# Transformer layer: two gated feed-forward blocks, self-attention with gating, and cross-attention

A Trainium2 kernel in Tile, and a series of changes to it. Each change is traced through the code, then its result is given.

The kernel runs one layer over 544 tokens held feature-major: `D` is the fp32 residual in eight [128, 544] tiles, and `XH` and `XL` are its float32r high and low parts. Weights stream through the `raw` slots, are split into `whi` and `wlo`, and each product is three matmuls summed in PSUM. In the feed-forward blocks the tiles in `SEVEN` use a seven-product scheme on two token halves of 272 columns, with operand combinations "t1" to "t4" built from `D`; the hidden tiles live in the `H` and `ft` slots and the down products are summed into the residual piece by piece. The scalar engine does activations and high parts, the vector engine low parts and sums, and GpSimd a share of the elementwise work. Semaphore waits come from tracked reads and writes of each tile, `turn` adds an issue order per engine, and `tail` holds work that is put off into the next step.

## The inputs

The reference program's inputs, by name, type and shape:

~~~text
x_prompt: float32 [1, 512, 1024]
x_sample: float32 [1, 32, 1024]
cache_k: float32 [1, 1, 1024, 4, 2, 64]
cache_v: float32 [1, 1, 1024, 4, 128]
cache_mem_k: float32 [1, 1, 256, 4, 256]
cache_mem_v: float32 [1, 1, 256, 4, 256]
mem_prompt: float32 [1, 256, 1024]
ffn1_w_gu: float32 [1, 1024, 5632]
ffn1_w_down: float32 [1, 2816, 1024]
ln1_g: float32 [1, 1024]
ln1_b: float32 [1, 1024]
w_in: float32 [1, 1024, 2560]
lambda_q1: float32 [1, 64]
lambda_k1: float32 [1, 64]
lambda_q2: float32 [1, 64]
lambda_k2: float32 [1, 64]
subln_g: float32 [1, 128]
gmlp_ln_g: float32 [1, 512]
gmlp_ln_b: float32 [1, 512]
gmlp_ws: float32 [1, 4, 128, 128]
gmlp_bs: float32 [1, 4, 128]
w_out: float32 [1, 1024, 1024]
ln2_g: float32 [1, 1024]
ln2_b: float32 [1, 1024]
cross_wq: float32 [1, 1024, 1024]
cross_wk: float32 [1, 1024, 1024]
cross_wv: float32 [1, 1024, 1024]
cross_wo: float32 [1, 1024, 1024]
ln3_g: float32 [1, 1024]
ln3_b: float32 [1, 1024]
ffn2_w_gu: float32 [1, 1024, 5632]
ffn2_w_down: float32 [1, 2816, 1024]
ln4_g: float32 [1, 1024]
ln4_b: float32 [1, 1024]
~~~

## The kernel

This version passes the check below. Parts that the changes do not touch are left out, as marked.

~~~python
import itertools
import math
from contextlib import ExitStack
import concourse.bass as bass
import concourse.tile as tile
from concourse import mybir
from concourse.masks import make_identity
from concourse._compat import with_exitstack
F32 = mybir.dt.float32
F32R = mybir.dt.float32r
I32 = mybir.dt.int32
AF = mybir.ActivationFunctionType
ALU = mybir.AluOpType
AX = mybir.AxisListType
P = 128
D_MODEL = 1024
NK = 8
NP_TOK = 512
NS_TOK = 32
T = NP_TOK + NS_TOK
HALF = 272
HALVES = ((0, HALF), (HALF, T))
TOK_TILES = ((0, 128), (128, 128), (256, 128), (384, 128), (512, 32))
PIECES = {
    "ffn1": ((0, 2), (2, 8), (8, 14), (14, 22)),
    "ffn2": ((0, 2), (2, 8), (8, 14), (14, 22)),
}
HEADS = 4
HD = 64
PAST = 1024
NMEM = 256
ALPHA = 2.0 ** 0.25
LAM_INIT = 0.2
F32_MAX = 3.4e38
EPS = 1e-5
SLOPES = [2.0 ** (-2 * (h + 1)) for h in range(HEADS)]
CH = 1024
FIRST = 512
SEVEN = {"ffn1": range(2, 22), "ffn2": range(4, 22)}
SEVEN_DOWN = {"ffn1": ((2, 8), (8, 14)), "ffn2": ((2, 8), (8, 14))}
EARLY = 2
POOL_LN = (7,)
POOL_LAST = (6, 7)
POOL_W = {
    "ck": (1, 2),
    "cmk": (1,),
    "cmv": (0, 1),
# ... lines 48 to 59 left out
POOL_W = [(k, i) for k, l in POOL_W.items() for i in l] + ["k", "mv", "v"]
GM_TAG = "scp"
SAMPLE_TAGS = ('pt', 'scp', 'acc', 'po')
ATT_TAG = "pt"
WOUT_K = (1, 4, 5, 7, 6, 0, 3, 2)
MID_ORDER = (
# ... lines 66 to 69 left out
MID_WEIGHTS = {"v1": (("v", 2), ("v", 3)), "g1": (("gv", 2), ("gv", 3))}
# ... lines 71 to 77 left out
CROSS_ORDER = (
# ... lines 79 to 81 left out
CROSS_WEIGHTS = {"t": (("cmk", 0), ("cmk", 1)), "p": (("cmv", 0), ("cmv", 1))}
for _i in range(8):
    CROSS_WEIGHTS[f"k{_i}"] = (("wk", _i),)
    CROSS_WEIGHTS[f"q{_i}"] = CROSS_WEIGHTS[f"c{_i}"] = (("wq", _i),)
for _i in range(2):
    CROSS_WEIGHTS[f"v{_i}"] = tuple(("wv", 4 * _i + j) for j in range(4))
def ffn_steps(tag):
    steps, m = [], 0
    for lo, hi in PIECES[tag]:
        while m < hi + EARLY * (lo == 0) or m < SEVEN[tag][0] + EARLY:
            n = 4 if tag == "ffn2" and m == 0 else 1
            steps.append((range(m, m + n),))
            m += n
        steps.append((lo, hi))
        if (lo, hi) in SEVEN_DOWN[tag]:
            steps.insert(-1, (range(m, m + 1),))
            m += 1
    return steps
def stream_order():
    order = []
    def folded(entries):
        order.extend(entries + entries[:4])
    def ffn(tag):
        for step in ffn_steps(tag):
            if len(step) == 1:
                gu = [(tag + s, m) for m in step[0] for s in "gu"]
                if len(step[0]) > 1:
                    folded(gu)
                else:
                    order.extend(gu)
            else:
                down = [(tag + "d", *step, m) for m in range(NK)]
                if step == PIECES[tag][-1]:
                    folded(down)
                else:
                    order.extend(down)
    ffn("ffn1")
    first = [("q", 0), ("k", 0), ("q", 1), ("k", 1)]
    order.extend(first + [("v", 0), ("v", 1), ("gv", 0), ("gv", 1)] + first)
    for step in MID_ORDER:
        order.extend(MID_WEIGHTS.get(step, ()))
    folded([("wout", m) for m in range(NK)])
    order.extend(("mem", i) for i in range(2))
    for step in CROSS_ORDER:
        order.extend(CROSS_WEIGHTS.get(step, ()))
    folded([("wo", m) for m in range(NK)])
    ffn("ffn2")
    return order
def by_seven(e):
    if e[0].endswith("d"):
        return e[1:3] in SEVEN_DOWN[e[0][:4]]
    return e[0][:4] in SEVEN and e[0][4:] in ("g", "u") and e[1] in SEVEN[e[0][:4]]
def second_of_seven(e):
    return by_seven(e) and (e[3] % 2 == 1 if e[0].endswith("d") else e[0][4] == "u")
def stream_size(e):
    return (e[2] - e[1]) * P if e[0].endswith("d") else CH
@with_exitstack
def layer_kernel(ctx, tc, d):
    nc = tc.nc
    V, S, G, PE, DMA = nc.vector, nc.scalar, nc.gpsimd, nc.tensor, nc.sync
    cnt = [0]
    def nm(s):
        cnt[0] += 1
        return f"{s}_{cnt[0]}"
    gp = ctx.enter_context(tc.tile_pool(name="gp", bufs=1))
    wp = ctx.enter_context(tc.tile_pool(name="wp", bufs=1))
    acc_pool = ctx.enter_context(tc.tile_pool(name="accp", bufs=2, space=bass.MemoryType.PSUM))
    aux_pool = ctx.enter_context(tc.tile_pool(name="auxp", bufs=2, space=bass.MemoryType.PSUM))
    def acc():
        return acc_pool.tile([P, 2, 512], F32, tag="acc", name=nm("acc"))
    def aux(tag):
        return aux_pool.tile([P, 512], F32, tag=tag, name=nm(tag), bufs=1)
    def scp():
        return aux_pool.tile([P, 512], F32, tag="scp", name=nm("scp"))
    def t1(dt=F32):
        return gp.tile([P, HALF], dt, tag="t1", name=nm("t1"), bufs=3)
    def lnt(tag, bufs, dt=F32):
        return gp.tile([P, HALF], dt, tag=tag, name=nm(tag), bufs=bufs)
    def tiny(w=8, dt=F32, tag="tiny"):
        return gp.tile([P, w], dt, tag=tag, name=nm(tag), bufs=16)
# ... lines 162 to 169 left out
    def pool_if(key):
        return G if key in POOL_W else V
    def copy_if(key, out, in_):
        if key in POOL_W:
            S.activation(out, in_, AF.Copy)
        else:
            V.tensor_copy(out, in_)
    def on_pool(i):
        return order[i] in POOL_W
    def parts(i, n):
        return [slice(0, FIRST), slice(FIRST, n)] if i == 0 else [slice(0, n)]
    def emit_raw(upto):
        while state["raw"] < min(upto, len(order)):
# ... lines 183 to 189 left out
            t = wp.tile([P, CH], F32, tag="raw", name=nm("raw"), bufs=3)
# ... lines 191 to 196 left out
    def split_w(src, n, eng):
        hi = wp.tile([P, CH], F32R, tag="whi", name=nm("whi"), bufs=4)
        lo = wp.tile([P, CH], F32R, tag="wlo", name=nm("wlo"), bufs=4)
        S.activation(hi[:, :n], src, AF.Copy)
        eng.tensor_tensor(out=lo[:, :n], in0=src, in1=hi[:, :n].bitcast(F32), op=ALU.subtract)
        return hi, lo
    def load_sums(i, up):
# ... lines 204 to 207 left out
        s31 = fp.tile([P, CH], F32, tag="s31", name=nm("s31"), bufs=2)[:, :n]
        a22 = fp.tile([P, CH], F32, tag="a22", name=nm("a22"), bufs=1)[:, :n]
# ... lines 210 to 214 left out
    class Seven:
        def __init__(self, g, u):
            (self.s31, self.a22), self.w, self.done = u, {}, set()
            self.n = self.a22.shape[1] // 2
            self.g = g[:, : 2 * self.n]
        def step(self, f):
# ... lines 221 to 234 left out
            if f == "D":
                hi, lo = (fp.tile([P, FIRST], F32R, tag=t, name=nm(t), bufs=1)[:, :n] for t in ("whi4", "wlo4"))
            else:
                hi, lo = (wp.tile([P, CH], F32R, tag=t, name=nm(t), bufs=4)[:, : 2 * n] for t in ("whi", "wlo"))
# ... lines 239 to 245 left out
        def all(self):
            for f in ("sums", "A", "B", "C"):
                self.step(f)
            return self
    turns = {}
    def turn(ins, last=None):
        e = ins.ins.engine
        if not state.get("turns"):
            return ins
        if e in turns:
            tc.add_manual_dep(
                ins.ins, turns[e].ins.name,
                mybir.DependencyInfo(mybir.DependencyClass.NoSync, mybir.DependencyReason.DATA), reason="turn",
            )
        turns[e] = last or ins
        return ins
    def emit_split(upto):
        while state["split"] < min(upto, len(order)):
# ... lines 264 to 274 left out
            else:
                hi = wp.tile([P, CH], F32R, tag="whi", name=nm("whi"), bufs=4)
                lo = wp.tile([P, CH], F32R, tag="wlo", name=nm("wlo"), bufs=4)
# ... lines 278 to 285 left out
    def chunks(key, n=1, ahead=1):
        i = state["next"]
        assert order[i][0] == key, (order[i], key)
        state["next"] = i + n
        emit_raw(i + n + 2)
        emit_split(i + n + ahead)
        return [split.pop(j) for j in range(i, i + n)]
    def seven():
        i = state["next"]
        assert by_seven(order[i]) and by_seven(order[i + 1])
        state["next"] = i + 2
        emit_raw(i + 4)
        emit_split(i + 3)
        return split.pop(i).all(), split.get(i + 2)
    def mm3(ps, cols, wh, wl, xh, xl, first, last):
        for p_, (a, b) in zip(ps, cols):
            PE.matmul(p_, lhsT=wh, rhs=xh[:, a:b], start=first, stop=False)
        for p_, (a, b) in zip(ps, cols):
            PE.matmul(p_, lhsT=wh, rhs=xl[:, a:b], start=False, stop=False)
        for p_, (a, b) in zip(ps, cols):
            PE.matmul(p_, lhsT=wl, rhs=xh[:, a:b], start=False, stop=last)
    def proj(ps, cols, ch, xh, xl, nk, ko=None):
        wh, wl = ch
        for i, k in enumerate(ko or range(nk)):
            ks = slice(k * P, (k + 1) * P)
            mm3(ps, cols, wh[:, ks], wl[:, ks], xh[k], xl[k], i == 0, i == nk - 1)
    def const(shape, dt=F32, name=None):
        return gp.tile(shape, dt, name=nm(name or "const"))
    lnp = const([P, 64], name="lnp")
    XH = [gp.tile([P, T], F32R, name=nm("xh")) for _ in range(NK)]
    XL = [gp.tile([P, T], F32R, name=nm("xl")) for _ in range(NK)]
    D = [gp.tile([P, T], F32, name=nm("res")) for _ in range(NK)]
    def split_x(k):
        S.activation(XH[k], D[k], AF.Copy)
        V.tensor_tensor(out=XL[k], in0=D[k], in1=XH[k].bitcast(F32), op=ALU.subtract)
# ... lines 321 to 361 left out
    class PostNorm:
        def __init__(self, idx, order, alpha=1.0, last=False):
            self.idx, self.order, self.alpha, self.last = idx, order, alpha, last
            self.shift, self.s, self.q = {}, {}, {}
            self.prev, self.count = {}, [0, 0]
# ... lines 367 to 415 left out
        def finish(self, hf):
# ... lines 417 to 422 left out
            def centre(m, eng=V, mean=self.m):
                dm = D[m][:, a:b]
                eng.tensor_tensor(out=dm, in0=dm, in1=mean, op=ALU.subtract)
# ... lines 426 to 480 left out
            def tile_after(m):
                with tc.issue_after(i_f.ins):
                    tile_out(m)
                if m == self.order[hf][-1]:
                    for dm, bc in biases:
                        G.tensor_scalar(out=dm, in0=dm, scalar1=bc, scalar2=None, op0=ALU.add)
            return [lambda m=m: tile_after(m) for m in self.order[hf]]
    FOLDED = [(0, 0), (0, 1), (1, 1), (1, 0)]
    FOLDED_ORDER = [[4 * g + j for f, g in FOLDED if f == hf for j in range(4)] for hf in range(2)]
    def folded(keys):
        held = {}
        for hf, g in FOLDED:
            for j in range(4):
                m = 4 * g + j
                if (hf, g) != (1, 1):
                    held[m] = chunks(keys[m])[0]
                yield m, hf, held.pop(m) if hf else held[m]
            if (hf, g) == (0, 0):
                held.clear()
    def proj_into_norm(key, xh, xl, nk, ln, ko=None):
        todo, share = [], 0
        for i, (m, hf, ch) in enumerate(folded([key] * NK)):
            if i % 2 == 0:
                ps = acc()
            proj([ps[:, i % 2, :HALF]], [HALVES[hf]], ch, xh, xl, nk, ko)
            issued = ln.add(m, hf, ps[:, i % 2, :HALF])
            if ln.count[hf] == NK:
                todo = ln.finish(hf)
# ... lines 509 to 516 left out
    def both(ch, xh, xl, nk):
        ps = acc()
        proj([ps[:, 0, :HALF], ps[:, 1, :HALF]], HALVES, ch, xh, xl, nk)
        return ps[:, :, :HALF]
    def v3(t_):
        return t_.rearrange("p (h n) -> p h n", n=HALF)
    def ffn(tag, ln, split_start, meanwhile=None):
        with tc.tile_pool(name=nm("ffn"), bufs=1) as fp:
            pieces, seven_down = PIECES[tag], SEVEN_DOWN[tag]
            H_bufs = 23 if split_start else 22
            ft_bufs = 4 if split_start else 3
            state["fp"] = fp
            def htile():
                return fp.tile([P, T], F32R, tag="H", name=nm("H"), bufs=H_bufs)
            def ftile(dt=F32):
                return fp.tile([P, T], dt, tag="ft", name=nm("ft"), bufs=ft_bufs)
            def split_h(hi, lo, src):
                turn(S.activation(hi, src, AF.Copy))
                turn(V.tensor_tensor(out=lo, in0=src, in1=hi.bitcast(F32), op=ALU.subtract))
            class Whole:
                def begin(self):
                    self.f = ftile()
                    return self.f
                def part(self, cs):
                    if cs.start == 0:
                        self.hi, self.lo = htile(), htile()
                    split_h(self.hi[:, cs], self.lo[:, cs], self.f[:, cs])
                def steps(self):
                    return [lambda: self.part(slice(0, T))]
            class Pair:
                def block(self, f):
                    if f == "b11":
                        return self.e[:, h0], self.e[:, h1]
                    ts, cs = {
                        "b21": (self.o, h0), "b22": (self.o, h1),
                        "t1": (self.t13, h0), "t3": (self.t13, h1), "t4": (self.t42, h0), "t2": (self.t42, h1),
                    }[f]
                    return [t_[:, cs] for t_ in ts]
                def first(self):
                    self.e = htile()
                    split_h(self.e[:, h0], self.e[:, h1], self.fe[:, h0])
                    turn(
                        V.scalar_tensor_tensor(
                            out=self.fe[:, h0], in0=self.fe[:, h0], scalar=-1.0, in1=self.fe[:, h1],
                            op0=ALU.mult, op1=ALU.subtract,
                        )
                    )
                def o_split(self):
                    self.o, self.t42, self.t13 = ((htile(), htile()) for _ in range(3))
                    split_h(*self.o, self.fo)
                def t3(self):
                    turn(V.tensor_tensor(out=self.fe[:, h1], in0=self.fo[:, h1], in1=self.fe[:, h1], op=ALU.subtract))
                def t2_t4(self):
                    fe, fo = self.fe, self.fo
                    turn(
                        V.scalar_tensor_tensor(
                            out=fo[:, h1], in0=fe[:, h0], scalar=-1.0, in1=fo[:, h1], op0=ALU.mult, op1=ALU.subtract
                        )
                    )
                    turn(V.tensor_tensor(out=fo[:, h0], in0=fo[:, h0], in1=fo[:, h1], op=ALU.subtract))
                def t42_split(self):
                    split_h(*self.t42, self.fo)
                def t13_split(self):
                    split_h(*self.t13, self.fe)
            class Half:
                def __init__(self, pair, odd):
                    self.pair, self.odd = pair, odd
                def begin(self):
                    self.f = ftile()
                    if self.odd:
                        self.pair.fo = self.f
                    else:
                        self.pair.fe = self.f
                    return self.f
                def steps(self):
                    p = self.pair
                    return [p.o_split, p.t3, p.t2_t4, p.t42_split, p.t13_split] if self.odd else [p.first]
                def part(self, cs):
                    if cs.stop == T:
                        for f in self.steps():
                            f()
            def gate_up(h, cs, pg, pu):
                ft = h.begin() if cs.start == 0 else h.f
                fv = ft[:, cs].rearrange("p (h n) -> p h n", n=HALF)
                S.activation(fv, pg, AF.Silu)
                V.scalar_tensor_tensor(out=fv, in0=fv, scalar=0.5, in1=pu, op0=ALU.mult, op1=ALU.mult)
                h.part(cs)
            B = {}
            def combine():
                for f in ("t2", "t3", "t4"):
                    B[f] = [fp.tile([P, 4, HALF], F32R, name=nm("tb")) for _ in range(2)]
                for k in range(4):
                    b11, b12 = D[k][:, :HALF], D[k][:, HALF:]
                    b21, b22 = D[k + 4][:, :HALF], D[k + 4][:, HALF:]
                    t = {f: part() for f in (*B, "t1")}
                    for f, x0, x1 in (
                        ("t1", b11, b12), ("t2", t["t1"], b22), ("t3", b22, b12), ("t4", b21, t["t2"])
                    ):
                        if f in ("t1", "t2"):
                            V.scalar_tensor_tensor(
                                out=t[f], in0=x0, scalar=-1.0, in1=x1, op0=ALU.mult, op1=ALU.subtract
                            )
                        else:
                            G.tensor_tensor(out=t[f], in0=x0, in1=x1, op=ALU.subtract)
                        if f == "t1":
                            continue
                        S.activation(B[f][0][:, k], t[f], AF.Copy)
                        V.tensor_tensor(
                            out=B[f][1][:, k], in0=t[f], in1=B[f][0][:, k].bitcast(F32), op=ALU.subtract
                        )
            def t1_late(*ks):
                ft = ftile()
                for k, t in zip(ks, (ft[:, h0], ft[:, h1])):
                    turn(
                        V.scalar_tensor_tensor(
                            out=t, in0=D[k][:, h0], scalar=-1.0, in1=D[k][:, h1], op0=ALU.mult, op1=ALU.subtract
                        )
                    )
                    split_h(XH[k][:, h1], XL[k][:, h1], t)
            def block(f, k):
                if f == "t1":
                    return XH[k][:, HALF:], XL[k][:, HALF:]
                if f in B:
                    return [t_[:, k] for t_ in B[f]]
                kk = k + 4 * (f[1] == "2")
                cs = slice(*HALVES[int(f[2]) - 1])
                return XH[kk][:, cs], XL[kk][:, cs]
            def product(ps, w, f, first, blocks=block, nk=NK // 2):
                wh, wl = w
                chain = []
                for k in range(nk):
                    ks = slice(k * P, (k + 1) * P)
                    xh, xl = blocks(f, k)
                    for i, (w_, x_) in enumerate(((wh, xh), (wh, xl), (wl, xh))):
                        chain.append(
                            PE.matmul(
                                ps, lhsT=w_[:, ks], rhs=x_, start=first and k + i == 0, stop=k == nk - 1 and i == 2,
                                skip_group_check=True,
                            )
                        )
                turn(chain[0], chain[-1])
            def part():
                return lnt("hp", 6)
            tail, units = [], itertools.count()
            def finish_tail(n=9):
                for f in tail[:n]:
                    f()
                del tail[:n]
            h0, h1 = slice(0, HALF), slice(HALF, T)
            def pair_of_tiles():
                now, nxt = seven()
                state["turns"] = True
                pa, px, py = scp()[:, :HALF], acc()[:, 0, :HALF], aux(("pt", "po")[next(units) % 2])[:, :HALF]
                return now, (nxt.step if isinstance(nxt, Seven) else lambda f: None), (pa, px, py)
            def gate_up_seven(h):
                now, step, (pa, px, py) = pair_of_tiles()
                w = now.w
                s1, u2, y1 = (part() for _ in range(3))
                product(pa, w["a11"], "b11", True)
                finish_tail(1)
                now.step("D")
                turn(S.activation(s1, pa, AF.Copy))
                finish_tail(1)
                product(px, w["s2"], "t2", True)
                turn(V.tensor_tensor(out=u2, in0=px, in1=s1, op=ALU.subtract))
                step("sums")
                step("A")
                product(py, w["s3"], "t3", True)
                turn(V.tensor_tensor(out=y1, in0=py, in1=s1, op=ALU.subtract))
                finish_tail(2)
                product(pa, w["a12"], "b21", False)
                ht = h.begin()
                turn(S.activation(ht[:, h0], pa, AF.Silu))
                product(px, w["s1"], "t1", False)
                turn(V.tensor_tensor(out=y1, in0=px, in1=y1, op=ALU.add))
                step("B")
                finish_tail(1)
                step("C")
                product(py, w["a22"], "t4", False)
                turn(V.tensor_tensor(out=u2, in0=py, in1=u2, op=ALU.add))
                turn(
                    V.scalar_tensor_tensor(
                        out=ht[:, h0], in0=ht[:, h0], scalar=0.5, in1=u2, op0=ALU.mult, op1=ALU.mult
                    )
                )
                finish_tail(1)
                product(px, w["s4"], "b22", False)
                rest = [*tail]
                tail.clear()
                def tail1():
                    turn(V.tensor_tensor(out=s1, in0=px, in1=s1, op=ALU.subtract))
                def tail2():
                    turn(S.activation(ht[:, h1], s1, AF.Silu))
                    turn(
                        V.scalar_tensor_tensor(
                            out=ht[:, h1], in0=ht[:, h1], scalar=-0.5, in1=y1, op0=ALU.mult, op1=ALU.mult
                        )
                    )
                tail.extend((tail1, tail2, *rest, *h.steps()))
            def down_seven(m, pairs):
                now, step, (pa, px, py) = pair_of_tiles()
                w = now.w
                s1, u2, y1 = (part() for _ in range(3))
                def mul(ps, w_, f, first):
                    product(ps, w_, f, first, lambda f_, k: pairs[k].block(f_), len(pairs))
                def add(eng, dst, a_, op):
                    turn(eng.tensor_tensor(out=dst, in0=dst, in1=a_, op=op))
                mul(pa, w["a11"], "b11", True)
                finish_tail(1)
                now.step("D")
                turn(S.activation(s1, pa, AF.Copy))
                finish_tail()
                mul(px, w["s2"], "t2", True)
                turn(V.tensor_tensor(out=u2, in0=px, in1=s1, op=ALU.subtract))
                step("sums")
                step("A")
                mul(py, w["s3"], "t3", True)
                turn(V.tensor_tensor(out=y1, in0=py, in1=s1, op=ALU.subtract))
                mul(pa, w["a12"], "b21", False)
                add(V, D[m][:, h0], pa, ALU.add)
                mul(px, w["s1"], "t1", False)
                turn(V.tensor_tensor(out=y1, in0=px, in1=y1, op=ALU.add))
                add(G, D[m + 1][:, h1], y1, ALU.subtract)
                step("B")
                step("C")
                mul(py, w["a22"], "t4", False)
                turn(V.tensor_tensor(out=u2, in0=py, in1=u2, op=ALU.add))
                add(V, D[m + 1][:, h0], u2, ALU.add)
                mul(px, w["s4"], "b22", False)
                def tail1():
                    turn(V.tensor_tensor(out=s1, in0=px, in1=s1, op=ALU.subtract))
                    add(G, D[m][:, h1], s1, ALU.add)
                tail.append(tail1)
            def is_seven():
                i = state["next"]
                return i < len(order) and by_seven(order[i])
            hs, pairs = {}, {}
            def new_tiles(lo, hi):
                by_pairs = (lo, hi) in seven_down
                for m in range(lo, hi):
                    if not by_pairs:
                        hs[m] = None
                    elif m % 2 == 0:
                        pairs[m] = Pair()
                        hs[m], hs[m + 1] = Half(pairs[m], 0), Half(pairs[m], 1)
            def tile_of(m):
                if hs[m] is None:
                    hs[m] = Whole()
                return hs[m]
            for lo, hi in pieces:
                new_tiles(lo, hi)
            for step in ffn_steps(tag):
                if len(step) == 1:
                    m = step[0][0]
                    if len(step[0]) > 1:
                        for j, hf, ch in folded([tag + "g", tag + "u"] * 4):
                            if j % 2 == 0:
                                ps = acc()
                            proj([ps[:, j % 2, :HALF]], [HALVES[hf]], ch, XH, XL, NK)
                            if j % 2:
                                gate_up(
                                    tile_of(j // 2), slice(*HALVES[hf]), ps[:, 0:1, :HALF], ps[:, 1:2, :HALF]
                                )
                        combine()
                    elif m in SEVEN[tag]:
                        if m == SEVEN[tag][0]:
                            tail.extend((lambda: t1_late(0, 1), lambda: t1_late(2, 3)))
                        gate_up_seven(tile_of(m))
                    else:
                        if m == 0:
                            combine()
                        pg = both(chunks(tag + "g")[0], XH, XL, NK)
                        pu = both(chunks(tag + "u")[0], XH, XL, NK)
                        gate_up(tile_of(m), slice(0, T), pg, pu)
                else:
                    lo, hi = step
                    nk = hi - lo
                    if step in seven_down:
                        late = [tail.pop()] if hs[hi] is not None and isinstance(hs[hi], Whole) else []
                        for m in range(0, NK, 2):
                            down_seven(m, [pairs[k] for k in range(lo, hi, 2)])
                        tail.extend(late)
                    elif step != pieces[-1]:
                        for m in range(NK):
                            if meanwhile and lo == 0 and m == 1:
                                with tc.issue_after(state["dma"].ins):
                                    meanwhile(ftile)
                            ps = both(
                                chunks(tag + "d")[0], [hs[k].hi for k in range(lo, hi)],
                                [hs[k].lo for k in range(lo, hi)], nk,
                            )
                            V.scalar_tensor_tensor(
# ... lines 809 to 811 left out
                    else:
                        proj_into_norm(
                            tag + "d", [hs[k].hi for k in range(lo, hi)], [hs[k].lo for k in range(lo, hi)], nk, ln
                        )
                if not is_seven():
                    finish_tail()
                    turns.clear()
                    state["turns"] = False
    mid_consts = tc.tile_pool(name="midc", bufs=1)
    mc = mid_consts.__enter__()
    base = mc.tile([P, 512], F32, name="base")
    base_s = mc.tile([P, 512], F32, name="base_s")
    base_n = mc.tile([P, NS_TOK], F32, name="base_n")
    gcol = mc.tile([P, 1], F32, name="gcol")
    cvec = mc.tile([P, 1], F32, name="cvec")
    comb = mc.tile([P, 64], F32, name="comb")
    grow = mc.tile([P, 512], F32, name="grow")
    brow = mc.tile([P, 512], F32, name="brow")
    bsr = mc.tile([P, 4, P], F32, name="bsr")
    gcols = mc.tile([P, 4], F32, name="gcols")
    bcols = mc.tile([P, 4], F32, name="bcols")
    wsh = mc.tile([P, 4, P], F32R, name="wsh")
    wsl = mc.tile([P, 4, P], F32R, name="wsl")
    nlam = mc.tile([P, 1], F32, name="nlam")
    slope_s = [mc.tile([P, 1], F32, name=f"slope_s{pr}") for pr in range(2)]
    def mid_constants(temp):
        def neg_abs(dst, w, pats):
            ti = temp(I32)[:, :512]
            for p0, p1, b_ in pats:
                G.iota(ti[p0:p1, :w], pattern=[[-1, w]], base=b_, channel_multiplier=1)
            S.activation(dst, ti[:, :w], AF.Abs)
            S.activation(dst, dst, AF.Copy, scale=-1.0)
        neg_abs(base, 512, [(0, P, 384)])
        G.memset(base[0:64, 448:512], -1e30)
        neg_abs(base_s, 512, [(32 * j, 32 * j + 32, PAST) for j in range(4)])
        neg_abs(base_n, NS_TOK, [(32 * j, 32 * j + 32, 0) for j in range(4)])
        lam4 = temp(F32)[:, : 4 * HD]
        DMA.dma_start(out=lam4, in_=d["lam"].partition_broadcast(P))
        l2, le = tiny(), tiny()
        lw = t1()
        for j in range(2):
            V.tensor_tensor(
# ... lines 854 to 860 left out
        V.tensor_tensor(out=nlam, in0=le[:, 1:2], in1=le[:, 0:1], op=ALU.subtract)
        V.tensor_scalar(out=nlam, in0=nlam, scalar1=-LAM_INIT, scalar2=None, op0=ALU.add)
        DMA.dma_start(out=gcol, in_=d["subln"])
        V.tensor_scalar(out=gcol, in0=gcol, scalar1=1.0 - LAM_INIT, scalar2=None, op0=ALU.mult)
        G.memset(cvec, 1.0)
        for j in (1, 3):
# ... lines 867 to 869 left out
                G.memset(slope_s[pr][64 * j : 64 * j + 64], -SLOPES[2 * pr + j])
        idv = identF.rearrange("p (h m q) -> p h m q", h=2, m=2)
        V.tensor_tensor(
            out=comb.rearrange("p (h q) -> p h q", h=2), in0=idv[:, :, 0], in1=idv[:, :, 1], op=ALU.add
        )
        DMA.dma_start(out=grow, in_=d["glng"].partition_broadcast(P))
        S.activation(grow, grow, AF.Copy, scale=0.5)
        DMA.dma_start(out=brow, in_=d["glnb"].partition_broadcast(P))
        DMA.dma_start(out=bsr, in_=d["gbs"].partition_broadcast(P))
        wst = temp(F32)[:, :512]
        DMA.dma_start(out=wst, in_=d["gws"])
        for g in range(4):
            G.affine_select(
# ... lines 883 to 885 left out
        wsf = wst.rearrange("p (g t) -> p g t", g=4)
        S.activation(wsh, wsf, AF.Copy)
        V.tensor_tensor(out=wsl, in0=wsf, in1=wsh.bitcast(F32), op=ALU.subtract)
        DMA.dma_start(out=gcols, in_=d["glngc"])
        V.tensor_scalar(out=gcols, in0=gcols, scalar1=0.25, scalar2=None, op0=ALU.mult)
        DMA.dma_start(out=bcols, in_=d["glnbc"])
        S.activation(bsr, bsr, AF.Copy, scale=0.5)
        V.tensor_scalar(out=bcols, in0=bcols, scalar1=64.0, scalar2=None, op0=ALU.mult)
        sums = scp()
        for i, w_ in enumerate((wsh, wsl)):
            PE.matmul(sums, lhsT=ones128, rhs=w_.rearrange("p g t -> p (g t)"), start=i == 0, stop=i == 1)
        for g in range(4):
            V.scalar_tensor_tensor(
                out=bsr[:, g], in0=sums[:, g * P : (g + 1) * P], scalar=bcols[:, g : g + 1], in1=bsr[:, g],
                op0=ALU.mult, op1=ALU.add,
            )
    ffn("ffn1", PostNorm(0, FOLDED_ORDER), False, mid_constants)
    with tc.tile_pool(name="mid", bufs=1) as mp:
        def mt(tag, bufs, w=512, dt=F32):
            return mp.tile([P, w], dt, tag=tag, name=nm(tag), bufs=bufs)
        def psum(tag):
            return acc()[:, 0] if tag == "acc" else scp() if tag == "scp" else aux(tag)
        O = [mp.tile([P, T], F32, name=nm("o")) for _ in range(HEADS)]
        M = mp.tile([P, 4, T], F32, name="M")
        GT = mp.tile([P, 5, 512], F32, name="GT")
        QS = [[mp.tile([P, 2, P], F32R, name=nm("qs")) for _ in range(2)] for _ in range(2)]
# ... lines 912 to 914 left out
        KN, VT = {}, {}
        def qk_tiles():
            return [mp.tile([P, T], F32R, tag="qk", name=nm("qk"), bufs=8) for _ in range(4)]
        def q_out(h, qk, ps, cs):
            qs = 0.125 / SLOPES[h]
            qh, ql = qk[0], qk[1]
            S.activation(v3(qh[:, cs]), ps, AF.Copy, scale=qs)
            V.scalar_tensor_tensor(
                out=v3(ql[:, cs]), in0=ps, scalar=qs, in1=v3(qh[:, cs]).bitcast(F32),
                op0=ALU.mult, op1=ALU.subtract,
            )
        def q_done(h, qk):
            hp = h % 2
            for m in range(2):
                rows = slice(64 * m, 64 * m + 64)
                c = 64 * hp + 32 * m
                for src, dst in zip(qk[:2], QS[h // 2]):
                    G.tensor_copy(dst[rows, hp, c : c + 32], src[rows, NP_TOK:T])
        def split_out(f, hi, lo, ps, cs):
            S.activation(v3(f[:, cs]), ps, AF.Copy)
            copy_if("kh", hi[:, cs], f[:, cs])
            pool_if("k").tensor_tensor(out=lo[:, cs], in0=f[:, cs], in1=hi[:, cs].bitcast(F32), op=ALU.subtract)
        def k_done(h, qk, kf):
            DMA.dma_start(out=d["kT"][h], in_=kf)
            kn = [mp.tile([P, NS_TOK], F32R, name=nm("kn"), tag="kn", bufs=4) for _ in range(2)]
            for t_, s_ in zip(kn, qk[2:]):
                G.tensor_copy(t_, s_[:, NP_TOK:T])
            KN[h] = kn
# ... lines 943 to 958 left out
        def summed(ps, tt):
            w = TOK_TILES[tt][1]
            f = t1()[:w, :256]
            S.activation(f, ps[:w], AF.Copy)
            if tt == 4:
                V.tensor_tensor(out=f, in0=ps[w : 2 * w], in1=f, op=ALU.add)
            return f
        def v_tiles(pr, ch, tts):
            vt = VT.setdefault(pr, [])
            for n_, tt in enumerate(tts):
# ... lines 969 to 973 left out
                vt_ = mp.tile([P, 2, 2, P], F32R, tag="vt", name=nm("vt"), bufs=6)
# ... lines 975 to 981 left out
        def gelu2(out, x, tmp):
            S.activation(tmp, x, AF.Square, scale=math.sqrt(0.044715))
            V.scalar_tensor_tensor(out=tmp, in0=tmp, scalar=1.0, in1=x, op0=ALU.add, op1=ALU.mult)
            S.activation(tmp, tmp, AF.Tanh, scale=math.sqrt(2.0 / math.pi))
            V.scalar_tensor_tensor(out=out, in0=tmp, scalar=1.0, in1=x, op0=ALU.add, op1=ALU.mult)
        def gv_tiles(c, ch, tts):
            for n_, tt in enumerate(tts):
                a, w = TOK_TILES[tt]
                if n_ % 2 == 0:
                    ps2 = acc()
                ps = ps2[:, n_ % 2, :256]
                tok_major(ch, ps, tt)
                gelu2(GT[:w, tt, c * 256 : (c + 1) * 256], summed(ps, tt) if tt == 4 else ps[:w], t1()[:w, :256])
# ... lines 995 to 1037 left out
        ALL = slice(0, T)
        def head_q(h):
            QK[h] = qk_tiles()
            q_out(h, QK[h], both(chunks("q")[0], XH, XL, NK), ALL)
            q_done(h, QK[h])
        def head_k(h):
            split_out(O[h], QK[h][2], QK[h][3], both(chunks("k")[0], XH, XL, NK), ALL)
            k_done(h, QK[h], O[h])
# ... lines 1046 to 1125 left out
        SW = (512, 512, NS_TOK)
        def sample_scores(pr):
            ck = chunks("ck", 2)
            E = [mt("t2", 3), mt("t2", 3), mt("En", 1, NS_TOK)]
# ... lines 1130 to 1171 left out
            sT, sn = mp.tile([P, 8, 2, 64], F32R, name=nm("sT"), tag="sT"), mp.tile([P, 1, 2, 64], F32R, name=nm("sn"), tag="sn")
# ... lines 1173 to 1210 left out
        def u_proj(g):
            gelu2(v3(M[:, g]), both(chunks("u")[0], XH, XL, NK), v3(mt("tu", 2, T)))
        QK = {h: qk_tiles() for h in range(2)}
# ... lines 1214 to 1225 left out
        XS = mt("tu", 2, T, F32R)[:, : NK * 2 * NS_TOK].rearrange("p (k c) -> p k c", k=NK)
# ... lines 1227 to 1235 left out
        def split_mix(k, tiles, src):
            S.activation(tiles[0], src, AF.Copy)
            pool_if(("mix", k)).tensor_tensor(out=tiles[1], in0=src, in1=tiles[0].bitcast(F32), op=ALU.subtract)
            mixed[k] = tiles
        def mix_head(h):
            split_mix(h, [mp.tile([P, T], F32R, tag="qk", name=nm("qk"), bufs=8) for _ in range(2)], O[h])
        def mix_gated(g):
            for tt, n_, w in ((0, 4, P), (4, 1, NS_TOK)):
                gm = GT[:, tt : tt + n_, g * P : g * P + w]
                um = M[:, g, tt * P : tt * P + n_ * w].rearrange("p (c t) -> p c t", t=w)
                pool_if(("gated", g)).tensor_tensor(out=um, in0=um, in1=gm, op=ALU.mult)
            split_mix(4 + g, (XH[g], XL[g]), M[:, g])
# ... lines 1248 to 1270 left out
    with tc.tile_pool(name="cross", bufs=1) as cp:
        def t3(dt=F32):
            return cp.tile([P, 512], dt, tag="t3", name=nm("t3"), bufs=3)
        def ptile():
            return cp.tile([P, 512], F32R, tag="pt", name=nm("pt"), bufs=10)
        def qt():
            return cp.tile([P, T], F32R, tag="cq", name=nm("cq"), bufs=24)
        MTH, MTL = [], []
# ... lines 1279 to 1289 left out
        MKH = cp.tile([P, NK, NMEM], F32R, name="mkh")
        MKL = cp.tile([P, NK, NMEM], F32R, name="mkl")
# ... lines 1292 to 1299 left out
        MVH = [cp.tile([P, D_MODEL], F32R, name=nm("mvh")) for _ in range(2)]
        MVL = [cp.tile([P, D_MODEL], F32R, name=nm("mvl")) for _ in range(2)]
# ... lines 1302 to 1365 left out
        PT = {}
# ... lines 1367 to 1397 left out
        def sample_cross_scores():
            QC = [[qt()[:, :512].rearrange("p (k c) -> p k c", c=P) for _ in range(2)] for _ in range(2)]
# ... lines 1400 to 1459 left out
    def a(name):
        return np.asarray(inputs[name])
    x = np.concatenate([a("x_prompt")[0], a("x_sample")[0]], 0)
    xT = np.ascontiguousarray(x.T).reshape(NK, P, T)
    def mtile(w, c0):
        k = w.shape[0] // P
        return w[:, c0 : c0 + P].reshape(k, P, P).transpose(1, 0, 2).reshape(P, k * P)
    def ktile(w, c0, i):
        return w[2 * i * P : 2 * (i + 1) * P, c0 : c0 + 512].reshape(2, P, 512).transpose(1, 0, 2).reshape(P, CH)
    def rows4(w, i):
        return w[4 * i * P : 4 * (i + 1) * P].reshape(4, P, 256).transpose(1, 0, 2).reshape(P, CH)
# ... lines 1471 to 1481 left out
    def block(e):
        k = e[0]
        if k.startswith("ffn"):
            f, s = k[:4], k[4]
            if s == "d":
                ks = range(e[1], e[2])
                if by_seven(e):
                    ks = [*ks[::2], *ks[1::2]]
                return mtile(np.concatenate([dn[f][k_ * P : (k_ + 1) * P] for k_ in ks]), e[3] * P)
            return mtile(gu[f], e[1] * P + (dff if s == "u" else 0))
        if k in ("q", "k", "u"):
            return mtile(w_in, {"q": 0, "k": 512, "u": 1536}[k] + e[1] * P)
        if k in ("v", "gv"):
            c0 = (1024 if k == "v" else 2048) + 256 * (e[1] // 2)
            return rows4(w_in[:, c0 : c0 + 256], e[1] % 2)
        if k in sq:
            return mtile(sq[k], e[1] * P)
        if k == "wv":
            return ktile(wv, 512 * (e[1] // 4), e[1] % 4)
        if k == "ck":
            return ckT[e[1]]
        if k == "cv":
            return rows4(cv[:, 2 * (e[1] // 2) : 2 * (e[1] // 2) + 2].reshape(PAST, 256), e[1] % 2)
        if k == "mem":
            return memT[4 * e[1] : 4 * e[1] + 4].transpose(1, 0, 2).reshape(P, CH)
        if k == "cmk":
            return cmkT[4 * e[1] : 4 * e[1] + 4].transpose(1, 0, 2).reshape(P, CH)
        if k == "cmv":
            return cmv[e[1] * P : (e[1] + 1) * P]
        raise KeyError(k)
# ... lines 1512 to 1526 left out
OUTS = {
# ... lines 1528 to 1534 left out
def kernel(**inputs):
# ... lines 1536 to 1540 left out
    for name, arr in pack(inputs).items():
        arrays[f"in_{name}"] = arr
        d[name] = nc.dram_tensor(f"in_{name}", arr.shape, mybir.dt.from_np(arr.dtype), kind="ExternalInput").ap()
    for name, shape in OUTS.items():
        d[name] = nc.dram_tensor(f"out_{name}", shape, F32, kind="ExternalOutput").ap()
# ... lines 1546 to 1566 left out
~~~

## The check

Each version is built for the chip and then run in the instruction-level simulator with its race detector on. The run must end, and the outputs must be finite and agree with the reference within bounds. A version can fail by a data race (a PSUM bank conflict among them), a semaphore race, a deadlock, NaN or inf, wrong values, a read of memory that it has not written, or a refusal by the build. The simulator fills memory that was never written with NaN and refuses most reads of bytes that still belong to an earlier tile. Tile gives a tile its slot at its first write; tiles of one tag take their slots in the order in which the code first writes them, while other ready work may be reordered; a deadlock over slots is found when the kernel is built.

## Change 1, to the kernel above

~~~diff
--- before.py
+++ after.py
@@ -839,8 +839,8 @@
             ti = temp(I32)[:, :512]
             for p0, p1, b_ in pats:
                 G.iota(ti[p0:p1, :w], pattern=[[-1, w]], base=b_, channel_multiplier=1)
-            S.activation(dst, ti[:, :w], AF.Abs)
-            S.activation(dst, dst, AF.Copy, scale=-1.0)
+            V.tensor_copy(dst, ti[:, :w])
+            V.scalar_tensor_tensor(out=dst, in0=dst, scalar=-1.0, in1=dst, op0=ALU.mult, op1=ALU.min)
         neg_abs(base, 512, [(0, P, 384)])
         G.memset(base[0:64, 448:512], -1e30)
         neg_abs(base_s, 512, [(32 * j, 32 * j + 32, PAST) for j in range(4)])
@@ -873,7 +873,7 @@
             out=comb.rearrange("p (h q) -> p h q", h=2), in0=idv[:, :, 0], in1=idv[:, :, 1], op=ALU.add
         )
         DMA.dma_start(out=grow, in_=d["glng"].partition_broadcast(P))
-        S.activation(grow, grow, AF.Copy, scale=0.5)
+        V.tensor_scalar(out=grow, in0=grow, scalar1=0.5, scalar2=None, op0=ALU.mult)
         DMA.dma_start(out=brow, in_=d["glnb"].partition_broadcast(P))
         DMA.dma_start(out=bsr, in_=d["gbs"].partition_broadcast(P))
         wst = temp(F32)[:, :512]
~~~

In `mid_constants` the change builds `base`, `base_s` and `base_n` with a vector copy and an in-place `min` in place of two scalar-engine activations, and moves the halving of `grow` to the vector engine. Two things are to be checked: whether the converted int32 values and in-place `min` leave minus the absolute value in `dst`, and whether the masking `G.memset` on `base` lands after those writes.

`G.iota` leaves integers in `ti`: for `base` they run from 384 - 511 = -127 to 384 + 127 = 511, and for `base_s` from 1024 - 511 = 513 to a little above `PAST`, 1024. `V.tensor_copy(dst, ti[:, :w])` reads int32 and writes fp32. The Trainium skill's page "VectorE: DVE Perf Modes" says that integer operands are converted and are exact below 2^24, so no value changes. The next line forms `dst * -1.0` and takes the minimum with `dst`: 5 gives min(-5, 5) = -5, and -5 gives min(5, -5) = -5. Inputs and output name the same elements, so no element is replaced before its own read. `dst` holds minus the absolute value.

`G.memset(base[0:64, 448:512], -1e30)` stands after the call that fills `base` and covers part of what the vector engine wrote there. That write-after-write on one tile is tracked across engines, so the memset waits for the `min`. The halving of `grow` likewise waits for its DMA, and scaling by 0.5 gives the same value on the vector engine.

Verdict: it passes the check.

Result: the version passed the check.

## Change 2, on top of change 1

~~~diff
--- before.py
+++ after.py
@@ -22,7 +22,7 @@
 HALVES = ((0, HALF), (HALF, T))
 TOK_TILES = ((0, 128), (128, 128), (256, 128), (384, 128), (512, 32))
 PIECES = {
-    "ffn1": ((0, 2), (2, 8), (8, 14), (14, 22)),
+    "ffn1": ((0, 6), (6, 14), (14, 22)),
     "ffn2": ((0, 2), (2, 8), (8, 14), (14, 22)),
 }
 HEADS = 4
@@ -37,8 +37,7 @@
 CH = 1024
 FIRST = 512
 SEVEN = {"ffn1": range(2, 22), "ffn2": range(4, 22)}
-SEVEN_DOWN = {"ffn1": ((2, 8), (8, 14)), "ffn2": ((2, 8), (8, 14))}
-EARLY = 2
+SEVEN_DOWN = {"ffn1": (), "ffn2": ((2, 8), (8, 14))}
 POOL_LN = (7,)
 POOL_LAST = (6, 7)
 POOL_W = {
@@ -88,7 +87,7 @@
 def ffn_steps(tag):
     steps, m = [], 0
     for lo, hi in PIECES[tag]:
-        while m < hi + EARLY * (lo == 0) or m < SEVEN[tag][0] + EARLY:
+        while m < hi:
             n = 4 if tag == "ffn2" and m == 0 else 1
             steps.append((range(m, m + n),))
             m += n
@@ -523,8 +522,8 @@
     def ffn(tag, ln, split_start, meanwhile=None):
         with tc.tile_pool(name=nm("ffn"), bufs=1) as fp:
             pieces, seven_down = PIECES[tag], SEVEN_DOWN[tag]
-            H_bufs = 23 if split_start else 22
-            ft_bufs = 4 if split_start else 3
+            H_bufs = 23 if seven_down else 16
+            ft_bufs = 4 if seven_down else 2
             state["fp"] = fp
             def htile():
                 return fp.tile([P, T], F32R, tag="H", name=nm("H"), bufs=H_bufs)
@@ -534,12 +533,12 @@
                 turn(S.activation(hi, src, AF.Copy))
                 turn(V.tensor_tensor(out=lo, in0=src, in1=hi.bitcast(F32), op=ALU.subtract))
             class Whole:
+                def __init__(self):
+                    self.hi, self.lo = htile(), htile()
                 def begin(self):
                     self.f = ftile()
                     return self.f
                 def part(self, cs):
-                    if cs.start == 0:
-                        self.hi, self.lo = htile(), htile()
                     split_h(self.hi[:, cs], self.lo[:, cs], self.f[:, cs])
                 def steps(self):
                     return [lambda: self.part(slice(0, T))]
@@ -603,12 +602,12 @@
                 h.part(cs)
             B = {}
             def combine():
-                for f in ("t2", "t3", "t4"):
+                for f in ("t2", "t3", "t1", "t4"):
                     B[f] = [fp.tile([P, 4, HALF], F32R, name=nm("tb")) for _ in range(2)]
                 for k in range(4):
                     b11, b12 = D[k][:, :HALF], D[k][:, HALF:]
                     b21, b22 = D[k + 4][:, :HALF], D[k + 4][:, HALF:]
-                    t = {f: part() for f in (*B, "t1")}
+                    t = {f: part() for f in B}
                     for f, x0, x1 in (
                         ("t1", b11, b12), ("t2", t["t1"], b22), ("t3", b22, b12), ("t4", b21, t["t2"])
                     ):
@@ -618,24 +617,11 @@
                             )
                         else:
                             G.tensor_tensor(out=t[f], in0=x0, in1=x1, op=ALU.subtract)
-                        if f == "t1":
-                            continue
                         S.activation(B[f][0][:, k], t[f], AF.Copy)
                         V.tensor_tensor(
                             out=B[f][1][:, k], in0=t[f], in1=B[f][0][:, k].bitcast(F32), op=ALU.subtract
                         )
-            def t1_late(*ks):
-                ft = ftile()
-                for k, t in zip(ks, (ft[:, h0], ft[:, h1])):
-                    turn(
-                        V.scalar_tensor_tensor(
-                            out=t, in0=D[k][:, h0], scalar=-1.0, in1=D[k][:, h1], op0=ALU.mult, op1=ALU.subtract
-                        )
-                    )
-                    split_h(XH[k][:, h1], XL[k][:, h1], t)
             def block(f, k):
-                if f == "t1":
-                    return XH[k][:, HALF:], XL[k][:, HALF:]
                 if f in B:
                     return [t_[:, k] for t_ in B[f]]
                 kk = k + 4 * (f[1] == "2")
@@ -779,8 +765,6 @@
                                 )
                         combine()
                     elif m in SEVEN[tag]:
-                        if m == SEVEN[tag][0]:
-                            tail.extend((lambda: t1_late(0, 1), lambda: t1_late(2, 3)))
                         gate_up_seven(tile_of(m))
                     else:
                         if m == 0:
@@ -792,10 +776,8 @@
                     lo, hi = step
                     nk = hi - lo
                     if step in seven_down:
-                        late = [tail.pop()] if hs[hi] is not None and isinstance(hs[hi], Whole) else []
                         for m in range(0, NK, 2):
                             down_seven(m, [pairs[k] for k in range(lo, hi, 2)])
-                        tail.extend(late)
                     elif step != pieces[-1]:
                         for m in range(NK):
                             if meanwhile and lo == 0 and m == 1:
@@ -889,7 +871,7 @@
         DMA.dma_start(out=gcols, in_=d["glngc"])
         V.tensor_scalar(out=gcols, in0=gcols, scalar1=0.25, scalar2=None, op0=ALU.mult)
         DMA.dma_start(out=bcols, in_=d["glnbc"])
-        S.activation(bsr, bsr, AF.Copy, scale=0.5)
+        V.tensor_scalar(out=bsr, in0=bsr, scalar1=0.5, scalar2=None, op0=ALU.mult)
         V.tensor_scalar(out=bcols, in0=bcols, scalar1=64.0, scalar2=None, op0=ALU.mult)
         sums = scp()
         for i, w_ in enumerate((wsh, wsl)):
~~~

The change regroups `ffn1` into three pieces with plain down products, drops `EARLY` and `t1_late`, resizes `H` and `ft`, and has `combine` write "t1" into its own tiles. Two things are to be checked: whether the `ffn2` pool, with the two added `tb` tiles, fits in SBUF, and whether 16 `H` and two `ft` slots in `ffn1` are released before later tiles need them.

An `H` or `ft` tile takes 544 * 4 = 2,176 bytes per partition, a `tb` tile 4,352, and `s31`, `a22`, `whi4` and `wlo4` 16,384 together. For `ffn2`, 23 `H`, 4 `ft` and 8 `tb` together with these make 109,952 bytes. The printed tiles of `cross` alone take 111,616. With `wp` at 45,056, `cross` and the earlier 101,248-byte `ffn2` pool exceed 224 KiB together, so `ffn2` opens in the room that `cross` gives back, which is more than 109,952. `ffn1` falls from 96,896 to 90,368 bytes.

Pieces of 6, 8 and 8 `Whole` tiles use at most 16 `H`. `is_seven()` is false ahead of every `ffn1` down step, so `finish_tail()` empties `tail` first, and the next piece's splits are written after those readers. The split that frees an `ft` runs at `finish_tail(2)`, before `ht = h.begin()`; the `temp` tiles of `mid_constants` follow one another. In `ffn2`, three pairs hold 21 `H` and tile 14 two more, 23. `combine` splits "t1" from `D` before any down product.

Verdict: it passes the check.

Result: the version passed the check.

## Change 3, on top of change 1

~~~diff
--- before.py
+++ after.py
@@ -22,7 +22,7 @@
 HALVES = ((0, HALF), (HALF, T))
 TOK_TILES = ((0, 128), (128, 128), (256, 128), (384, 128), (512, 32))
 PIECES = {
-    "ffn1": ((0, 2), (2, 8), (8, 14), (14, 22)),
+    "ffn1": ((0, 6), (6, 14), (14, 22)),
     "ffn2": ((0, 2), (2, 8), (8, 14), (14, 22)),
 }
 HEADS = 4
@@ -38,7 +38,6 @@
 FIRST = 512
 SEVEN = {"ffn1": range(2, 22), "ffn2": range(4, 22)}
 SEVEN_DOWN = {"ffn1": ((2, 8), (8, 14)), "ffn2": ((2, 8), (8, 14))}
-EARLY = 2
 POOL_LN = (7,)
 POOL_LAST = (6, 7)
 POOL_W = {
@@ -88,7 +87,7 @@
 def ffn_steps(tag):
     steps, m = [], 0
     for lo, hi in PIECES[tag]:
-        while m < hi + EARLY * (lo == 0) or m < SEVEN[tag][0] + EARLY:
+        while m < hi:
             n = 4 if tag == "ffn2" and m == 0 else 1
             steps.append((range(m, m + n),))
             m += n
@@ -779,8 +778,6 @@
                                 )
                         combine()
                     elif m in SEVEN[tag]:
-                        if m == SEVEN[tag][0]:
-                            tail.extend((lambda: t1_late(0, 1), lambda: t1_late(2, 3)))
                         gate_up_seven(tile_of(m))
                     else:
                         if m == 0:
@@ -791,6 +788,9 @@
                 else:
                     lo, hi = step
                     nk = hi - lo
+                    if lo == 0:
+                        t1_late(0, 1)
+                        t1_late(2, 3)
                     if step in seven_down:
                         late = [tail.pop()] if hs[hi] is not None and isinstance(hs[hi], Whole) else []
                         for m in range(0, NK, 2):
@@ -889,7 +889,7 @@
         DMA.dma_start(out=gcols, in_=d["glngc"])
         V.tensor_scalar(out=gcols, in0=gcols, scalar1=0.25, scalar2=None, op0=ALU.mult)
         DMA.dma_start(out=bcols, in_=d["glnbc"])
-        S.activation(bsr, bsr, AF.Copy, scale=0.5)
+        V.tensor_scalar(out=bsr, in0=bsr, scalar1=0.5, scalar2=None, op0=ALU.mult)
         V.tensor_scalar(out=bcols, in0=bcols, scalar1=64.0, scalar2=None, op0=ALU.mult)
         sums = scp()
         for i, w_ in enumerate((wsh, wsl)):
~~~

The change regroups `ffn1` into three pieces, removes `EARLY`, calls `t1_late` directly before the first piece's down products, and moves the `bsr` scaling to the vector engine. Two things are to be checked: whether every `ffn1` `SEVEN` tile finds "t1" in the second halves of `XH` and `XL` at its product, and whether the steps work with `SEVEN_DOWN["ffn1"]` as it stands.

The first piece is `(0, 6)` and the loop is `while m < hi`, so `ffn_steps("ffn1")` gives tiles 0 to 5 and then `(0, 6)`. `SEVEN["ffn1"]` is `range(2, 22)`: tiles 2, 3, 4 and 5 pass through `gate_up_seven` before that step. Only `t1_late` writes "t1" into `XH` and `XL`, and its two calls stand in the branch of the down step. When tile 2 issues `product(px, w["s1"], "t1", False)`, `block` returns `XH[k][:, HALF:], XL[k][:, HALF:]`, which still hold the plain input block b12 in place of -b11 - b12. The overwrite waits for these readers, so nothing races; the operand is finite and wrong.

`px` feeds `y1` and, in `tail1`, `s1`. Gate and up values of columns 272 to 543 are therefore wrong in four tiles.

`SEVEN_DOWN["ffn1"]` lists `(2, 8)` and `(8, 14)`, neither of which is a piece now. `by_pairs` is false, every tile is `Whole`, and a piece needs at most 16 of 22 `H` slots, so the steps themselves work. The wrong tiles enter the down products of `(0, 6)` and reach the outputs.

Verdict: it gives wrong values.

Result: the version gave wrong values.

~~~text
output 0 (1, 512, 1024): relative error 5.212e-01 (under 2e-2 is asked for); farthest at (0, 445, 477): -56.160194396972656 for 63.14311599731445
output 1 (1, 32, 1024): relative error 7.503e-01 (under 2e-2 is asked for); farthest at (0, 18, 134): -39.2859992980957 for 65.60211181640625
output 2 (1, 1, 512, 4, 2, 64): relative error 3.407e-01 (under 2e-2 is asked for); farthest at (0, 0, 368, 1, 0, 52): -8.351203918457031 for 4.886281967163086
output 3 (1, 1, 512, 4, 128): relative error 3.458e-01 (under 2e-2 is asked for); farthest at (0, 0, 472, 1, 102): -12.305829048156738 for -0.879159688949585
output 4 (1, 1, 256, 4, 256): relative error 4.321e-07 (under 2e-2 is asked for); farthest at (0, 0, 167, 1, 140): 4.138951778411865 for 4.138948440551758
[cut]
~~~

## Change 4, on top of change 1

~~~diff
--- before.py
+++ after.py
@@ -38,7 +38,6 @@
 FIRST = 512
 SEVEN = {"ffn1": range(2, 22), "ffn2": range(4, 22)}
 SEVEN_DOWN = {"ffn1": ((2, 8), (8, 14)), "ffn2": ((2, 8), (8, 14))}
-EARLY = 2
 POOL_LN = (7,)
 POOL_LAST = (6, 7)
 POOL_W = {
@@ -88,7 +87,7 @@
 def ffn_steps(tag):
     steps, m = [], 0
     for lo, hi in PIECES[tag]:
-        while m < hi + EARLY * (lo == 0) or m < SEVEN[tag][0] + EARLY:
+        while m < hi:
             n = 4 if tag == "ffn2" and m == 0 else 1
             steps.append((range(m, m + n),))
             m += n
@@ -779,8 +778,6 @@
                                 )
                         combine()
                     elif m in SEVEN[tag]:
-                        if m == SEVEN[tag][0]:
-                            tail.extend((lambda: t1_late(0, 1), lambda: t1_late(2, 3)))
                         gate_up_seven(tile_of(m))
                     else:
                         if m == 0:
@@ -791,6 +788,9 @@
                 else:
                     lo, hi = step
                     nk = hi - lo
+                    if lo == 0:
+                        t1_late(0, 1)
+                        t1_late(2, 3)
                     if step in seven_down:
                         late = [tail.pop()] if hs[hi] is not None and isinstance(hs[hi], Whole) else []
                         for m in range(0, NK, 2):
@@ -889,7 +889,7 @@
         DMA.dma_start(out=gcols, in_=d["glngc"])
         V.tensor_scalar(out=gcols, in0=gcols, scalar1=0.25, scalar2=None, op0=ALU.mult)
         DMA.dma_start(out=bcols, in_=d["glnbc"])
-        S.activation(bsr, bsr, AF.Copy, scale=0.5)
+        V.tensor_scalar(out=bsr, in0=bsr, scalar1=0.5, scalar2=None, op0=ALU.mult)
         V.tensor_scalar(out=bcols, in0=bcols, scalar1=64.0, scalar2=None, op0=ALU.mult)
         sums = scp()
         for i, w_ in enumerate((wsh, wsl)):
~~~

The change removes `EARLY`, calls `t1_late` directly before the first piece's down products instead of through `tail`, and moves the `bsr` scaling to the vector engine. Two things are to be checked: whether `t1_late` overwrites the halves of `XH` and `XL` after their last plain reader and before the first "t1" product, and whether `ft` and `H` slots suffice in the new step order.

`ffn_steps("ffn1")` gives tiles 0 and 1, step `(0, 2)`, then tile 2. Tiles 0 and 1 alone run `both(chunks(tag + "g")[0], XH, XL, NK)` and its "u" twin, the plain readers of all 544 columns. The `t1_late` calls stand after them, and tile 2 is the first of `SEVEN["ffn1"]`. The down products between read `hs[k].hi` and `hs[k].lo`. The calls also precede the loop over `m`, so `D` is what `combine` read. In `ffn2` the order is tiles 0 to 3, `(0, 2)`, tile 4. The overwrite waits for the earlier matmuls, and the "t1" products wait for it.

Each `t1_late` reads its `ft` tile within its own `split_h`, and the splits of the preceding tiles stand earlier, so 3 or 4 `ft` slots rotate freely. Tiles 0 and 1 give back 4 `H` after `(0, 2)`. Pairs 2, 4 and 6 hold 21, and `e` of tile 8 makes 22. At `(8, 14)`, `late` keeps back the two tiles of 14 until the 21 are read. The `bsr` scaling follows its DMA.

Verdict: it passes the check.

Result: the version passed the check.

## Change 5, to the kernel above

~~~diff
--- before.py
+++ after.py
@@ -873,7 +873,7 @@
             out=comb.rearrange("p (h q) -> p h q", h=2), in0=idv[:, :, 0], in1=idv[:, :, 1], op=ALU.add
         )
         DMA.dma_start(out=grow, in_=d["glng"].partition_broadcast(P))
-        S.activation(grow, grow, AF.Copy, scale=0.5)
+        V.tensor_scalar(out=grow, in0=grow, scalar1=0.5, scalar2=None, op0=ALU.mult)
         DMA.dma_start(out=brow, in_=d["glnb"].partition_broadcast(P))
         DMA.dma_start(out=bsr, in_=d["gbs"].partition_broadcast(P))
         wst = temp(F32)[:, :512]
@@ -889,7 +889,7 @@
         DMA.dma_start(out=gcols, in_=d["glngc"])
         V.tensor_scalar(out=gcols, in0=gcols, scalar1=0.25, scalar2=None, op0=ALU.mult)
         DMA.dma_start(out=bcols, in_=d["glnbc"])
-        S.activation(bsr, bsr, AF.Copy, scale=0.5)
+        V.tensor_scalar(out=bsr, in0=bsr, scalar1=0.5, scalar2=None, op0=ALU.mult)
         V.tensor_scalar(out=bcols, in0=bcols, scalar1=64.0, scalar2=None, op0=ALU.mult)
         sums = scp()
         for i, w_ in enumerate((wsh, wsl)):
~~~

The change moves the in-place halving of `grow` and of `bsr` in `mid_constants` from the scalar engine to the vector engine. Two things are to be checked: whether each `V.tensor_scalar` is ordered after the DMA that fills its tile, and whether `bsr` holds the halved values before the `V.scalar_tensor_tensor` loop adds `sums` into it.

`DMA.dma_start(out=grow, in_=d["glng"].partition_broadcast(P))` writes `grow`, and the halving on the next line reads and writes that tile. `bsr` is filled by its own `dma_start`, and its halving stands further down, after the `bcols` load. Both are read-after-write on one tile, so the vector instruction gets a wait on the DMA's completion semaphore; the engine that runs the halving decides which sequencer waits. Source and destination are the same elements. The Trainium skill's page "VectorE: DVE Perf Modes" finds harm in the two-port modes where output and input overlap partially, which an exact in-place pattern does not do.

The loop over `g` reads `bsr[:, g]` as `in1` and writes it back, four blocks of 128 columns. The halving covers all 512 columns and stands before `sums = scp()`. Reader and writer now share an engine, and the tracked dependency on `bsr` still orders the loop behind the finished write. Each block becomes `sums` times `bcols` plus half the loaded value, and `grow` is half its load.

Verdict: it passes the check.

Result: the version passed the check.

## Change 6, on top of change 1

~~~diff
--- before.py
+++ after.py
@@ -88,7 +88,7 @@
 def ffn_steps(tag):
     steps, m = [], 0
     for lo, hi in PIECES[tag]:
-        while m < hi + EARLY * (lo == 0) or m < SEVEN[tag][0] + EARLY:
+        while m < hi:
             n = 4 if tag == "ffn2" and m == 0 else 1
             steps.append((range(m, m + n),))
             m += n
@@ -791,6 +791,9 @@
                 else:
                     lo, hi = step
                     nk = hi - lo
+                    if lo == 0:
+                        t1_late(0, 1)
+                        t1_late(2, 3)
                     if step in seven_down:
                         late = [tail.pop()] if hs[hi] is not None and isinstance(hs[hi], Whole) else []
                         for m in range(0, NK, 2):
@@ -873,7 +876,7 @@
             out=comb.rearrange("p (h q) -> p h q", h=2), in0=idv[:, :, 0], in1=idv[:, :, 1], op=ALU.add
         )
         DMA.dma_start(out=grow, in_=d["glng"].partition_broadcast(P))
-        V.tensor_scalar(out=grow, in0=grow, scalar1=0.5, scalar2=None, op0=ALU.mult)
+        S.activation(grow, grow, AF.Copy, scale=0.5)
         DMA.dma_start(out=brow, in_=d["glnb"].partition_broadcast(P))
         DMA.dma_start(out=bsr, in_=d["gbs"].partition_broadcast(P))
         wst = temp(F32)[:, :512]
~~~

The change drops the `EARLY` terms from `ffn_steps`, adds direct `t1_late` calls before the first piece's down products beside the existing `tail` entries, and returns the `grow` scaling to the scalar engine. Two things are to be checked: whether `D` still holds the layer input at every `t1_late` call, and whether `ft` slots are free for each call's `ftile()`.

`ffn_steps("ffn1")` gives tiles 0 and 1, step `(0, 2)`, then tile 2. The direct calls at `lo == 0` read `D[0]` to `D[3]` before any down product and put -b11 - b12 into the second halves of `XH` and `XL`. Then eight down products leave PSUM through the `V.scalar_tensor_tensor(` after `ps = both(`, since `ps` is rebound for each `m`. The residual `D` is where the pieces are summed: `down_seven` accumulates onto it in place, as in `add(V, D[m][:, h0], pa, ALU.add)`. After the step `D` is no longer the layer input.

At tile 2, `if m == SEVEN[tag][0]:` still puts both `t1_late` calls into `tail`. The first two `finish_tail(1)` lines run them ahead of the "t1" product, and they overwrite the good halves with values of the changed `D`. "t2", "t3" and "t4" came from `combine` and the old `D`, so the seven products no longer cancel in tiles 2 to 21. `ffn2` does the same at tile 4.

For `ft`, each call's tile is read by its own `split_h`, so slots come free. The values are wrong.

Verdict: it gives wrong values.

Result: the version gave wrong values.

~~~text
output 0 (1, 512, 1024): relative error 8.784e-01 (under 2e-2 is asked for); farthest at (0, 446, 864): -52.63089370727539 for 140.41763305664062
output 1 (1, 32, 1024): relative error 1.292e+00 (under 2e-2 is asked for); farthest at (0, 24, 477): -122.25382232666016 for 58.781822204589844
output 2 (1, 1, 512, 4, 2, 64): relative error 4.772e-02 (under 2e-2 is asked for); farthest at (0, 0, 323, 0, 0, 3): 0.9062663316726685 for -0.9264776706695557
output 3 (1, 1, 512, 4, 128): relative error 4.767e-02 (under 2e-2 is asked for); farthest at (0, 0, 464, 2, 70): -0.05386832356452942 for 1.6832332611083984
output 4 (1, 1, 256, 4, 256): relative error 4.321e-07 (under 2e-2 is asked for); farthest at (0, 0, 167, 1, 140): 4.138951778411865 for 4.138948440551758
[cut]
~~~

## Change 7, on top of change 2

~~~diff
--- before.py
+++ after.py
@@ -617,11 +617,24 @@
                             )
                         else:
                             G.tensor_tensor(out=t[f], in0=x0, in1=x1, op=ALU.subtract)
+                        if f == "t1":
+                            continue
                         S.activation(B[f][0][:, k], t[f], AF.Copy)
                         V.tensor_tensor(
                             out=B[f][1][:, k], in0=t[f], in1=B[f][0][:, k].bitcast(F32), op=ALU.subtract
                         )
+            def t1_late(*ks):
+                ft = ftile()
+                for k, t in zip(ks, (ft[:, h0], ft[:, h1])):
+                    turn(
+                        V.scalar_tensor_tensor(
+                            out=t, in0=D[k][:, h0], scalar=-1.0, in1=D[k][:, h1], op0=ALU.mult, op1=ALU.subtract
+                        )
+                    )
+                    split_h(XH[k][:, h1], XL[k][:, h1], t)
             def block(f, k):
+                if f == "t1":
+                    return XH[k][:, HALF:], XL[k][:, HALF:]
                 if f in B:
                     return [t_[:, k] for t_ in B[f]]
                 kk = k + 4 * (f[1] == "2")
~~~

The change makes `combine` skip the split of "t1", defines `t1_late` again, and has `block` return the second halves of `XH` and `XL` for "t1". Two things are to be checked: whether those halves hold the split "t1" when `gate_up_seven` multiplies by it, and whether the `B["t1"]` tiles that `combine` still allocates may stay unwritten.

`block` now begins with `if f == "t1":` and returns `XH[k][:, HALF:], XL[k][:, HALF:]`. `split_x` and the norm fill these tiles with the layer input, and in the feed-forward code the one writer of their second halves is `split_h(XH[k][:, h1], XL[k][:, h1], t)` inside `t1_late`. The diff defines `t1_late`, but the version it starts from has neither the `tail.extend` at the first tile nor a call in the down branch, and the diff adds no call. So `product(px, w["s1"], "t1", False)` multiplies by b12 in place of -b11 - b12.

This meets tiles 2 to 21 of `ffn1` and 4 to 21 of `ffn2`. `px` goes into `y1` and, in `tail1`, into `s1`, so gate and up values of columns 272 to 543 are finite and wrong.

`combine` still allocates two `tb` tiles for "t1", and `continue` skips both writes to them. `block` returns before `if f in B:`, so nothing reads them, no slot is ever taken, and they cost only pool bytes. That place holds; the missing call gives wrong outputs.

Verdict: it gives wrong values.

Result: the version gave wrong values.

~~~text
output 0 (1, 512, 1024): relative error 9.762e-01 (under 2e-2 is asked for); farthest at (0, 307, 55): 58.22713851928711 for -153.4610595703125
output 1 (1, 32, 1024): relative error 1.431e+00 (under 2e-2 is asked for); farthest at (0, 13, 347): 63.45857620239258 for -113.88584899902344
output 2 (1, 1, 512, 4, 2, 64): relative error 5.933e-01 (under 2e-2 is asked for); farthest at (0, 0, 414, 0, 0, 48): 9.481989860534668 for -11.406718254089355
output 3 (1, 1, 512, 4, 128): relative error 5.963e-01 (under 2e-2 is asked for); farthest at (0, 0, 274, 3, 46): -19.318214416503906 for 0.3408517837524414
output 4 (1, 1, 256, 4, 256): relative error 4.321e-07 (under 2e-2 is asked for); farthest at (0, 0, 167, 1, 140): 4.138951778411865 for 4.138948440551758
[cut]
~~~

## Change 8, on top of change 2

~~~diff
--- before.py
+++ after.py
@@ -776,8 +776,10 @@
                     lo, hi = step
                     nk = hi - lo
                     if step in seven_down:
+                        late = [tail.pop()] if hs[hi] is not None and isinstance(hs[hi], Whole) else []
                         for m in range(0, NK, 2):
                             down_seven(m, [pairs[k] for k in range(lo, hi, 2)])
+                        tail.extend(late)
                     elif step != pieces[-1]:
                         for m in range(NK):
                             if meanwhile and lo == 0 and m == 1:
@@ -821,8 +823,8 @@
             ti = temp(I32)[:, :512]
             for p0, p1, b_ in pats:
                 G.iota(ti[p0:p1, :w], pattern=[[-1, w]], base=b_, channel_multiplier=1)
-            V.tensor_copy(dst, ti[:, :w])
-            V.scalar_tensor_tensor(out=dst, in0=dst, scalar=-1.0, in1=dst, op0=ALU.mult, op1=ALU.min)
+            S.activation(dst, ti[:, :w], AF.Abs)
+            S.activation(dst, dst, AF.Copy, scale=-1.0)
         neg_abs(base, 512, [(0, P, 384)])
         G.memset(base[0:64, 448:512], -1e30)
         neg_abs(base_s, 512, [(32 * j, 32 * j + 32, PAST) for j in range(4)])
~~~

The change restores the `late` handling that holds back one `tail` entry across `down_seven`, and returns `neg_abs` to two scalar-engine activations. Two things are to be checked: whether the popped entry is the split of `hs[hi]` and runs before that tile's `hi` and `lo` are read, and whether `AF.Abs` on int32 `ti` followed by the in-place copy gives the intended `dst`.

`SEVEN_DOWN["ffn1"]` is empty, so only `ffn2` enters the branch. At `(2, 8)`, `hs[8]` is a `Half` and `late` is empty. At `(8, 14)`, the inserted step has made `hs[14]` a `Whole`. Tile 13 left seven entries; the `finish_tail` calls of tile 14 run six, so `tail` becomes `tail1`, `tail2`, `t13_split` and, last through `*h.steps()`, the split of 14. `tail.pop()` takes that one. `t13_split` still runs in the first `down_seven`, before "t3" and "t1". `tail.extend(late)` queues the split behind one `tail1`, and the second `finish_tail(1)` of tile 15 runs it. Its `hi` and `lo` are first read in step `(14, 22)`.

`ti` for `base` runs from -127 to 511. The Trainium skill's page "ScalarE: Activation LUTs" gives fp32 internal compute and lists abs in every table set. `AF.Abs` writes |x| into fp32 `dst`, and the in-place copy with scale -1.0 makes it -|x|. `G.memset` overlaps that write on `base` and waits for it.

Verdict: it passes the check.

Result: the version passed the check.
